# A change to a kernel

A Trainium2 kernel in raw Bass. Each change is traced through the code before it is run; then its result is given, and at the end why.

## The inputs

From the reference program:

~~~python
D_MODEL = 1024
BATCH = 1
SEQ = 512
DEPTH = 2
DEC_BATCH = 1
DEC_SEQ = 32
PAST_LEN = 256
CHUNK = 64
PLE_DIM = 256
EPS = 1e-6
GM_CHUNK = 128
GM_GROUPS = 8
GM_DIM = D_MODEL
GM_GDIM = GM_DIM // GM_GROUPS
SSM_HEADS = 16
SSM_HEAD_DIM = 64
SSM_DIM = SSM_HEADS * SSM_HEAD_DIM
SSM_GROUPS = 2
SSM_STATE = 128
SSM_CONV = 4
SSM_CONV_DIM = SSM_DIM + 2 * SSM_GROUPS * SSM_STATE
RET_HEADS = 8
RET_DK = 128
RET_DV = 256
RET_QK = RET_HEADS * RET_DK
RET_V = RET_HEADS * RET_DV
ROPE_BASE = 10000.0
D_FF = 2816
FFN_CONV = 3
IN0 = 2 * GM_DIM + SSM_DIM + SSM_CONV_DIM + SSM_HEADS
MIX0 = GM_DIM + SSM_DIM
IN1 = 2 * RET_QK + 2 * RET_V
SPLIT0 = (GM_DIM, 2 * GM_DIM, 2 * GM_DIM + SSM_DIM, 2 * GM_DIM + SSM_DIM + SSM_CONV_DIM)
SPLIT1 = (RET_QK, 2 * RET_QK, 2 * RET_QK + RET_V)
kernel_name = 'chunk_causal_gmlp_ssd_retention_convffn_step'
~~~

The reference program's inputs, by name, type and shape:

~~~text
x_prompt: float32 [1, 512, 1024]
x_sample: float32 [1, 32, 1024]
state_ssm_conv: float32 [1, 3, 1536]
state_ssm: float32 [1, 16, 64, 128]
state_ret: float32 [1, 8, 128, 256]
state_ffn_conv: float32 [2, 1, 2, 2816]
p_prompt: float32 [2, 1, 512, 256]
p_sample: float32 [2, 1, 32, 256]
norm_mix: float32 [2, 1024]
norm_ffn: float32 [2, 1024]
norm_ple: float32 [2, 1024]
norm_final: float32 [1024]
l0_w_in: float32 [1024, 4624]
gm_v_gain: float32 [1024]
gm_w_s: float32 [8, 128, 128]
gm_b_s: float32 [8, 128]
ssm_conv_w: float32 [4, 1536]
ssm_conv_b: float32 [1536]
ssm_dt_bias: float32 [16]
ssm_a_log: float32 [16]
ssm_d: float32 [16]
ssm_norm: float32 [1024]
l0_w_out: float32 [2048, 1024]
l1_w_in: float32 [1024, 6144]
ret_norm: float32 [2048]
l1_w_out: float32 [2048, 1024]
ffn_w_gate: float32 [2, 1024, 2816]
ffn_w_up: float32 [2, 1024, 2816]
ffn_conv_w: float32 [2, 3, 2816]
ffn_conv_b: float32 [2, 2816]
ffn_w_down: float32 [2, 2816, 1024]
ple_w_gate: float32 [2, 1024, 1024]
ple_w_proj: float32 [2, 256, 1024]
~~~

## The kernel

This version passes the check below. Parts that the changes do not touch are left out, as marked.

~~~python
import numpy as np
P = 128
TP, TS = 512, 32
T = TP + TS
HALF = 256
D = 1024
KD = D // P
D_FF = 2816
FT = D_FF // P
FFN_PARTS = (8, 8, 6)
GROUPS = 8
SH, SP_, SN = 16, 64, 128
XBC = (SH * SP_ + 2 * 2 * SN) // P
RH, RDK, RDV = 8, 128, 256
PAST = 256
CH = 128
NC = TP // CH
# ... lines 18 to 77 left out
def build(nc, A, O):
# ... lines 79 to 81 left out
    F = mybir.dt.float32
    R = mybir.dt.float32r
# ... lines 84 to 99 left out
    with ctx:
        def sb(name, cols, dt=F):
            return ctx.enter_context(nc.sbuf_tensor(name, [P, cols], dt))
        sems = {}
        def sem(name):
            if name not in sems:
                sems[name] = ctx.enter_context(nc.semaphore(name))
            return sems[name]
        x = sb("x", KD * T)
        op_hi, op_lo = [sb("op0_hi", KD * T, R)], [sb("op0_lo", KD * T, R)]
        early = nc.sbuf_base
# ... lines 111 to 117 stand in the diff
        SLAB = 8 * P
        w_raw = sb("w_raw", RING * SLAB)
        w_hi = sb("w_hi", RING * SLAB, R)
        w_lo = sb("w_lo", RING * SLAB, R)
        vec = sb("vec", NVEC)
        rstd = sb("rstd", T)
        ident = sb("ident", P)
# ... lines 125 to 130 stand in the diff
        ffn_state = sb("ffn_state", 2 * FT * 2)
        ffn_tail = sb("ffn_tail", 2 * FT * 4)
        head_rows = sb("head_rows", 3 * SH)
# ... lines 134 to 143 stand in the diff
            def take(self, n):
                v = arena[:, self.at:self.at + n]
                self.at += n
                assert self.at <= ARENA, self.at
                return v
        V_OVER = GROUPS * VT - KD * T
        bc_tok = arena[:, 0:512]
        NP_ = (NC + 1) * SH
        xbc = arena[:, V_OVER:V_OVER + XBC * T]
# ... lines 153 to 159 stand in the diff
        r = Region(temps)
        xpad = r.take(2 * (T + 6))
        conv = r.take(2 * (T + 3))
        w_spatial, bs_pad = r.take(D), r.take(D)
        dt_t = r.take(T)
        r = Region(temps)
        x_tok, xs, xsd, y_tok, mix = (r.take(n) for n in (D, D, D, D, 2 * 512))
        z_buf = arena[:, temps:temps + 2 * T]
        s_prompt, s_sample = r.take(D), r.take(D)
        (dt_b, da, cs, ecs, dte, etot, p_d) = (r.take(NP_) for _ in range(7))
        ms_v = ssq[:, 0:(NC + 1) * GROUPS]
# ... lines 171 to 182 left out
        dmat = r.take(RH * CH)
        qdec = r.take(RH * CH)
# ... lines 185 to 189 left out
        sc = r.take(NC * CH + TS)
# ... lines 191 to 195 left out
        proj = ctx.enter_context(nc.psum_tensor("proj", [P, 4, 512], F))
        Q = ctx.enter_context(nc.psum_tensor("Q", [P, 4, 512], F))
# ... lines 198 to 201 left out
        consts_in = sem("consts_in")
        stored = sem("stored")
        def part(buf, n, lo, size, pitch=T):
            if isinstance(n, int):
                return buf[:, n * pitch + lo:n * pitch + lo + size]
            return buf[:, ds((n * pitch + lo).v, size)]
# ... lines 208 to 211 left out
        def four(ap):
            return ap.rearrange("p (a b) -> p a b", a=4)
        def out_prompt(g, rows=P):
            q = g.mod(2)
            return proj[0:rows, 2 * q:2 * q + 2, 0:HALF]
        def out_sample(g, rows=P):
# ... lines 218 to 225 left out
        def slab(pe, ph, n, ops, ready=None, k0=0, ks=None):
# ... lines 227 to 231 left out
            for m in range(ph.m):
# ... lines 233 to 235 left out
                for k in ks:
                    if ready:
                        pe.wait_ge(ready[0], ready[1] + k)
                    lo = slot * SLAB + (k * ph.m + m) * P
                    passes = ((w_hi, op_hi[ops]), (w_hi, op_lo[ops]), (w_lo, op_hi[ops]))
                    for j, (w, o) in enumerate(passes):
                        for half in range(2):
                            size = HALF if half == 0 else HALF + TS
                            at = (k0 + k) * T + half * HALF
                            last = nc.tensor.matmul(proj[:, 2 * g.mod(2) + half, 0:size], w[:, lo:lo + P],
                                                    o[:, at:at + size], start=(k == 0 and j == 0),
                                                    stop=(k == ph.kt - 1 and j == 2))
                if ph.kt - 1 in ks:
                    last.then_inc(tile_done, 1)
        def mean_square(pe, name, free=()):
            pe.wait_ge(nsem("ssq"), ncount(name, "ssq", KD))
# ... lines 252 to 256 left out
        def split_high(act, s):
# ... lines 258 to 261 left out
            nc.scalar.activation(w_hi[:, c:c + width], w_raw[:, c:c + width], ACT.Copy).then_inc(w_hi_done, 1)
# ... lines 263 to 277 left out
        def act_root(act, name):
            act.wait_ge(nsem("ms"), ncount(name, "ms", 1))
            nc.scalar.activation(rstd_root[:, 0:HALF], Q[:, 2, 0:HALF], ACT.Sqrt, bias=eps[:, 0:1], scale=1.0 / D)
            nc.scalar.activation(rstd_root[:, HALF:T], Q[:, 3, 0:HALF + TS], ACT.Sqrt, bias=eps[:, 0:1],
                                 scale=1.0 / D).then_inc(nsem("root"), 1)
# ... lines 283 to 286 left out
        def act_operand(act, name, n, src):
            gain, ops = NORM[name]
            nc.scalar.activation(part(op_hi[ops], n, 0, T), src, ACT.Copy, scale=col(gain, n))\
# ... lines 290 to 294 left out
                act.wait_ge(nsem("ssq"), ncount(name, "ssq", n + -1))
            nc.scalar.activation(sq[:, q * T:(q + 1) * T], src, ACT.Square).then_inc(nsem("sq"), 1)
        def dve_operand(dve, name, n, src):
            gain, ops = NORM[name]
            dve.wait_ge(nsem("hi"), ncount(name, "hi", n + 1))
            nc.vector.scalar_tensor_tensor(out=part(op_lo[ops], n, 0, T), in0=src, scalar=col(gain, n),
                                           in1=part(op_hi[ops], n, 0, T), op0=ALU.mult, op1=ALU.subtract)\
                .then_inc(nsem("lo"), 1)
# ... lines 303 to 311 left out
                pool.wait_ge(nsem("ssq"), ncount(name, "ssq", n))
            nc.gpsimd.tensor_tensor(ssq[:, :], ssq[:, :], sq[:, q * T:(q + 1) * T], ALU.add)\
                .then_inc(nsem("ssq"), 1)
# ... lines 315 to 328 left out
        U_FIRST = 4
        WARM = 8
        V_SCALED = {1: (0, 1, 2), 3: (3, 4, 5), 4: (6, 7)}
        SSD_PIECES = ((1, 1, 5, 2, 2),) * NC + ((1, 1, 5, 2, 3),)
        SSD_MIXED = ((), (2,), (3,), (5,), (6,))
# ... lines 334 to 340 stand in the diff
                head("heads_a", At(1, 2, i), 0)
                head("heads_a", At(2, 2, i), 0)
            between()
            for h in (5, 6, 7):
# ... lines 345 to 348 left out
        def _(sp):
            def load(dst, src):
                sp.dma_start(dst, src).then_inc(consts_in, 16)
# ... lines 352 to 375 left out
            first(1)
            load(ones[:, :], A["ones"])
            load(ident[:, :], A["ident"])
            first(2)
# ... lines 380 to 386 stand in the diff
            sp.dma_start(s_sample, A["ssm_state"]).then_inc(sem("s_in_loaded"), 16)
            weights("v", RING)
            weights("u")
            for name in ("xbc", "outa", "z", "outb", "gu00"):
# ... lines 391 to 420 left out
        def _(pool):
            sub, mul = ALU.subtract, ALU.mult
# ... lines 423 to 431 left out
            pool.wait_ge(sem("wdt_hi"), 1)
            nc.gpsimd.tensor_tensor(w_dt_lo[:, :], w_dt[:, :], w_dt_hi[:, :], sub).then_inc(sem("wdt_lo"), 1)
            phase("v")
# ... lines 435 to 440 stand in the diff
                    pool.wait_ge(sem("y_turned"), 2 * p)
                c = NC if p == 0 else p - 1
                three = lambda b, n: b[0:rows, 0:n * SP_].rearrange("p (h q) -> p h q", h=n)
                nc.gpsimd.tensor_tensor(three(y_tok, SH), three(x_tok, SH),
                                        head_rows[0:rows, 2 * SH:3 * SH].unsqueeze(2).broadcast_to([rows, SH, SP_]),
                                        mul).then_inc(sem("y_skip"), 1)
                pool.wait_ge(sem("xs_done"), p + 1)
                if p:
                    pool.wait_ge(sem("st_mm"), 2 * p)
# ... lines 450 to 459 stand in the diff
            phase("outb", lambda n: pool_square(pool, "n_ffn0", n))
            for layer in range(2):
                if layer:
# ... lines 463 to 497 left out
        def _(act):
            def run(dst, src, f, signal=None, **kw):
                ins = nc.scalar.activation(dst, src, f, **kw)
                if signal:
                    ins.then_inc(sem(signal), 1)
                return ins
# ... lines 504 to 519 left out
            for k in range(KD):
                act.wait_ge(sem(f"x_in{k}"), 16)
                run(part(op_hi[0], k, 0, T), part(x, k, 0, T), ACT.Copy, scale=col("mix0", k)).then_inc(nsem("hi"), 1)
# ... lines 523 to 529 left out
            run(w_dt_hi[:, :], w_dt[:, :], ACT.Copy, "wdt_hi")
# ... lines 531 to 549 left out
            def ya_high(g):
                act.wait_ge(sem("gm_ya"), 2 * g + 2)
                run(part(op_hi[1], g, 0, T), ya[:, (g % 2) * T:(g % 2 + 1) * T], ACT.Copy, "gm_hi")
            for n in range(KD):
# ... lines 554 to 558 left out
                if n == 1:
                    act.wait_ge(sem("gm_sum"), GROUPS)
                    run(ms_v, ms_v, ACT.Sqrt, "gm_root", bias=eps[:, 0:1], scale=1.0 / P)
                    act.wait_ge(consts_in, 16 * N_CONSTS)
                    run(a_row[:, :], head_rows[:, SH:2 * SH], ACT.Exp)
                    act.wait_ge(sem("dt_bias"), 1)
# ... lines 565 to 570 stand in the diff
                    run(dte, dte, ACT.Exp)
                    run(etot, etot, ACT.Exp, "decays")
                if n == 5:
                    act.wait_ge(sem("gm_vn"), GROUPS)
                    tok = v_tok[0:TS, :].rearrange("p (g e) -> p g e", g=GROUPS)
                    act.dma_start(O["gm_v"].rearrange("p (g e) -> p g e", g=GROUPS), tok[:, :, TP:VT])\
                        .then_inc(sem("gm_v_out"), 16)
                if n > U_FIRST:
                    ya_high(n - U_FIRST - 1)
            def conv_first(n):
# ... lines 581 to 584 left out
                run(conv[:, q * (T + 3):(q + 1) * (T + 3)], xpad[:, at:at + T + 3], ACT.Identity, "x_tap",
                    bias=col("ssm_b", n), scale=col("ssm_w", n))
            def conv_out(n):
# ... lines 588 to 590 left out
                run(part(conv_tail, n, 0, 6, 6).rearrange("p (a b) -> p a b", a=2), tail[:, :, TS:TS + 3], ACT.Copy,
# ... lines 592 to 595 left out
            late = KD - U_FIRST
            for n in range(XBC):
                split_ahead(act, PH["xbc"], At(n))
                conv_first(n)
                if n <= GROUPS - late:
# ... lines 601 to 605 left out
            def chunk(p, rows):
# ... lines 607 to 611 left out
                run(x_tok[0:rows, 0:512], Q[0:rows, 0, :], ACT.Copy, "x_copied")
                act.wait_ge(sem("x_turned"), 3 * p + 2)
                run(x_tok[0:rows, 512:D], Q[0:rows, 1, :], ACT.Copy, "x_copied")
                act.wait_ge(sem("x_turned"), 3 * p + 3)
                q2 = Q[0:rows, 2, :]
                if rows == CH:
                    run(bc_tok[0:rows, :], q2, ACT.Copy, "x_copied")
                else:
                    run(bc_tok[0:rows, 0:256], q2[:, 0:256], ACT.Copy)
                    run(two(bc_tok[0:rows, 256:512])[:, :, 0:rows], two(q2[:, 256:512])[:, :, 0:rows], ACT.Copy,
# ... lines 622 to 651 left out
            for layer in range(2):
                if layer:
# ... lines 654 to 677 left out
                    def head(name, h, h0):
# ... lines 679 to 683 left out
                        last = not h.k and h.c == RH - 1
# ... lines 685 to 772 left out
        def _(pe):
            def mm(out, w, o, start=True, stop=True):
                return nc.tensor.matmul(out, w, o, start=start, stop=stop)
# ... lines 776 to 786 left out
            def v_turn(g):
                q = g % 2
                pe.wait_ge(sem("v_gelu"), g + 1)
                if g >= 2:
                    pe.wait_ge(sem("gm_sq"), g - 1)
                    pe.wait_ge(sem("v_gained"), g - 1)
# ... lines 793 to 795 left out
                for c in range(NC):
                    nc.tensor.transpose(Q[:, 2 * q, c * CH:(c + 1) * CH], v[:, c * CH:(c + 1) * CH], ident[:, :])
                nc.tensor.transpose(Q[0:TS, 2 * q + 1, 0:P], v[:, TP:T], ident[:, :]).then_inc(sem("v_turned"), 1)
            def first_slab():
                def one_pass(w, o, j, signal):
                    for k in range(KD):
                        if signal:
                            pe.wait_ge(signal, k + 1)
                        for half in range(2):
                            size = HALF if half == 0 else HALF + TS
                            at = k * T + half * HALF
                            last = mm(proj[:, half, 0:size], w[:, k * P:(k + 1) * P], o[:, at:at + size],
                                      start=(k == 0 and j == 0), stop=(k == KD - 1 and j == 2))
                    return last
                pe.wait_ge(sem("warm"), 1)
                for _ in range(WARM):
                    mm(Q[:, 3, 0:HALF], rstd[:, 0:P], rstd[:, 0:HALF])
                pe.wait_ge(w_hi_done, 1)
                one_pass(w_hi, op_hi[0], 0, nsem("hi"))
                one_pass(w_hi, op_lo[0], 1, nsem("lo"))
# ... lines 816 to 818 left out
            for n in range(KD):
# ... lines 820 to 823 left out
                if n == 1:
                    pe.wait_ge(consts_in, 16 * N_CONSTS)
# ... lines 826 to 830 left out
            pe.wait_ge(sem("wdt_lo"), 1)
            qd_ = DT_GROUP % 2
            for k in range(KD):
                for j, (w, o) in enumerate(((w_dt_hi, op_hi[0]), (w_dt_hi, op_lo[0]), (w_dt_lo, op_hi[0]))):
                    for half in range(2):
                        size = HALF + TS * half
                        at = k * T + half * HALF
                        last = mm(proj[0:SH, 2 * qd_ + half, 0:size], w[:, k * SH:(k + 1) * SH], o[:, at:at + size],
                                  start=(k == 0 and j == 0), stop=(k == KD - 1 and j == 2))
            last.then_inc(tile_done, 1)
            def spatial(g):
                pe.wait_ge(sem("gm_vn"), g + 1)
# ... lines 843 to 862 stand in the diff
                    v_turn(KD - 1)
                elif n == 1:
                    pe.wait_ge(tile_read, DT_GROUP + 1)
                    pe.wait_ge(sem("gm_sq"), KD - 1)
                    pe.wait_ge(sem("v_gained"), KD - 1)
                    for c in range(NC + 1):
                        rows = CH if c < NC else TS
                        last = nc.tensor.transpose(Q[0:rows, 0, c * SH:(c + 1) * SH], dt_t[0:SH, c * CH:c * CH + rows],
# ... lines 871 to 880 stand in the diff
                    cs_sums()
            for n in range(XBC):
                slab(pe, PH["xbc"], At(n), 0)
                if KD - U_FIRST + n < GROUPS:
                    spatial(KD - U_FIRST + n)
            slab(pe, PH["outa"], At(0), 1, (sem("gm_lo"), 1))
# ... lines 887 to 891 left out
            def chunk(p, rows):
                c = NC if p == 0 else p - 1
                cols = lambda f: xbc[:, f * T + c * CH:f * T + c * CH + rows]
                state = s_sample if p == 0 else s_prompt
                hc = c * SH
                if p == 0:
                    pe.wait_ge(sem("x_silu"), XBC)
                    pe.wait_ge(sem("gm_ya"), 2 * GROUPS)
                else:
                    pe.wait_ge(sem("y_stored"), 2 * p)
                for half in range(2):
                    for f in range(4):
                        last = nc.tensor.transpose(Q[0:rows, half, f * P:(f + 1) * P], cols(4 * half + f), ident[:, :])
                    last.then_inc(sem("x_turned"), 1)
# ... lines 906 to 909 left out
                for g in range(2):
                    last = mm(Q[0:rows, 2, 256 + g * P:256 + g * P + rows], cols(8 + g), cols(10 + g))
                last.then_inc(sem("x_turned"), 1)
                def rows_of_cs(b):
                    if b == 1:
# ... lines 915 to 926 stand in the diff
                        pe.wait_ge(sem("x_copied"), 3 * p + 2)
                    for j in range(4):
                        h = 4 * b + j
                        m = mix[0:rows, (b % 2) * 512 + j * P:(b % 2) * 512 + j * P + rows]
                        last = mm(Q[0:rows, b // 2, (h % 8) * SP_:(h % 8 + 1) * SP_], m,
                                  xs[0:rows, h * SP_:(h + 1) * SP_])
                    last.then_inc(sem("y_mm"), 1)
# ... lines 934 to 947 left out
                for g in range(2):
                    mm(Q[0:rows, 2 + g, :], cols(10 + g), state[:, g * 512:(g + 1) * 512]).then_inc(sem("y_off"), 1)
                pe.wait_ge(sem("xsd_done"), p + 1)
                for g in range(2):
                    pe.wait_ge(sem("y_scaled"), 2 * p + g + 1)
                    mm(Q[:, 2 + g, :], bc_tok[0:rows, g * P:(g + 1) * P], xsd[0:rows, g * 512:(g + 1) * 512])\
                        .then_inc(sem("st_mm"), 1)
                between(SSD_PIECES[p][3])
                for half in range(2):
                    pe.wait_ge(sem("y_full"), 2 * p + half + 1)
                    for f in range(4):
                        last = nc.tensor.transpose(Q[:, half, f * P:f * P + rows],
                                                   y_tok[0:rows, (4 * half + f) * P:(4 * half + f + 1) * P],
                                                   ident[0:rows, 0:rows])
                    last.then_inc(sem("y_turned"), 1)
                between(SSD_PIECES[p][4])
            for p in range(NC + 1):
                chunk(p, TS if p == 0 else CH)
            assert done[0] == KD * KD
            phase("z", 0)
            phase("outb", 1, (nsem("lo"), ncount("n_yb", "lo", 1)), hook=norm("n_yb"))
            for layer in range(2):
                if layer:
                    def turn1(h):
                        pe.wait_ge(sem("r_kq"), (h * 2 + 2).v)
                        pe.wait_ge(sem("r_mix"), (h * 4 + 1).v)
                        for c in range(NC):
                            t = slice(c * CH, (c + 1) * CH)
                            last = mm(Q[:, 0, t], k_t[:, t], q_t[:, t])
                        last.then_inc(sem("r_scores"), 1)
                        mm(Q[0:TS, 1, 0:TS], k_t[:, TP:T], q_t[:, TP:T])
                        nc.tensor.transpose(Q[0:TS, 1, P:2 * P], k_t[:, TP:T], ident[:, :])
                        for c in range(NC):
                            t = slice(c * CH, (c + 1) * CH)
                            last = nc.tensor.transpose(Q[:, 2, t], k_t[:, t], ident[:, :])
                        last.then_inc(sem("r_kturn"), 1)
                    def turn2(h):
# ... lines 985 to 989 left out
                        for e in range(2):
                            last = nc.tensor.transpose(Q[0:TS, 1, e * P:(e + 1) * P], v_t[:, e * T + TP:(e + 1) * T],
                                                       ident[:, :])
                        last.then_inc(sem("r_vturn"), 1)
                    def turn3(h):
# ... lines 995 to 1000 left out
                        mm(Q[:, 1, 0:RDV], k_tok[0:TS, NC * RDK:], rv_tok[0:TS, NC * RDV:]).then_inc(sem("r_kv"), 1)
                    def turn4(h):
# ... lines 1003 to 1010 left out
                        mm(out, qd[:, TP:T], s_in, start=False).then_inc(sem("r_y"), 1)
                    def turn5(h):
# ... lines 1013 to 1017 left out
                        for e in range(2):
                            at = NC * RDV + e * P
                            last = nc.tensor.transpose(Q[:, 1, e * TS:(e + 1) * TS], yn[0:TS, at:at + P],
                                                       ident[0:TS, 0:TS])
                        last.then_inc(sem("r_yturn"), 1)
                    turns = (turn1, turn2, turn3, turn4, turn5)
                    def head(name, h, h0):
                        n = (h + -h0) * 6
                        first = not h.k and h.c == 0
                        last = not h.k and h.c == RH - 1
                        for r_ in range(6):
# ... lines 1029 to 1036 left out
                            slab(pe, PH[name], n + r_, 1, (nsem("lo"), ncount("n_mix1", "lo", 1)) if first and r_ == 0 else None)
# ... lines 1038 to 1056 left out
                for part_, nt in enumerate(FFN_PARTS):
                    if part_ == 0:
                        phase(f"gu{layer}0", 1 - HID[layer], (nsem("lo"), ncount(LAYER[layer], "lo", 1)), hook=norm(LAYER[layer]))
# ... lines 1060 to 1066 left out
                phase(f"gate{layer}", 1 - HID[layer], (nsem("lo"), ncount(PLE[layer], "lo", 1)))
            mean_square(pe, "n_out")
        def retention_dve(dve, scaled, add_to_x, group):
            add, sub, mul = ALU.add, ALU.subtract, ALU.mult
            tt = nc.vector.tensor_tensor
            stt = nc.vector.scalar_tensor_tensor
# ... lines 1073 to 1078 left out
            def turn1(h):
                over = lambda b: b.unsqueeze(1).broadcast_to([P, NC, CH])
                dve.wait_ge(sem("r_scores"), (h + 1).v)
                tt(four(sc[:, 0:TP]), four(Q[:, 0, :]), over(table(dmat, h)), mul).then_inc(sem("r_scd"), 1)
                tt(four(qd[:, 0:TP]), four(q_t[:, 0:TP]), over(table(qdec, h)), mul).then_inc(sem("r_scd"), 1)
# ... lines 1084 to 1103 left out
            def turn4(h):
# ... lines 1105 to 1121 left out
                for c in range(NC + 1):
                    rows = CH if c < NC else TS
                    nc.vector.tensor_scalar(yn[0:rows, c * RDV:(c + 1) * RDV], y(c), mv[0:rows, 2 * c:2 * c + 1],
                                            sd[0:rows, c:c + 1], sub, mul).then_inc(sem("r_norm"), 1)
# ... lines 1126 to 1147 left out
            def head(name, h, h0):
# ... lines 1149 to 1152 left out
                last = not h.k and h.c == RH - 1
# ... lines 1154 to 1174 left out
            def last(n):
# ... lines 1176 to 1179 left out
        def _(dve):
            add, sub, mul = ALU.add, ALU.subtract, ALU.mult
            tt = nc.vector.tensor_tensor
            stt = nc.vector.scalar_tensor_tensor
# ... lines 1184 to 1214 left out
                    dve.wait_ge(nsem("ssq"), k)
                tt(ssq[:, :], ssq[:, :], sq[:, q * T:(q + 1) * T], add).then_inc(nsem("ssq"), 1)
# ... lines 1217 to 1223 left out
            def v_gain(g):
# ... lines 1225 to 1230 left out
                tt(four(v_tok[:, at:at + TP]), four(Q[:, 2 * q, :]), gain.unsqueeze(1).broadcast_to([P, NC, P]), mul)
                tt(v_tok[0:TS, at + TP:at + VT], Q[0:TS, 2 * q + 1, 0:P], gain[0:TS, :], mul)\
                    .then_inc(sem("v_gained"), 1)
            def v_sum(g):
                q = g % 2
                c0 = g * (NC + 1)
                nc.vector.tensor_reduce(ms_v[:, c0:c0 + NC], four(v_sq[:, q * VT:q * VT + TP]), AX.X, add)
# ... lines 1238 to 1245 left out
            scaled(At(DT_GROUP), lambda c, w: dt_t[0:SH, c:c + w], rows=SH)
            steps = [0]
            def link(ins):
                steps[0] += 1
                ins.then_inc(sem("dt_steps"), 1)
                dve.wait_ge(sem("dt_steps"), steps[0])
            n_ = NC * SH
            by_head = lambda b: b.rearrange("p (c h) -> p c h", h=SH)
            spread = lambda row: row.unsqueeze(1).broadcast_to([P, NC + 1, SH])
            def dt_bias():
                link(nc.vector.memset(dt_b, 0.0))
                dve.wait_ge(sem("dt_turned"), 1)
                dve.wait_ge(consts_in, 16 * N_CONSTS)
                nc.vector.tensor_copy(dt_b[:, 0:n_], Q[:, 0, 0:n_])
                link(nc.vector.tensor_copy(dt_b[0:TS, n_:], Q[0:TS, 0, n_:NP_]))
                tt(by_head(dt_b), by_head(dt_b), spread(head_rows[:, 0:SH]), add).then_inc(sem("dt_bias"), 1)
            def dt_softplus():
                dve.wait_ge(sem("dt_exp"), 1)
                link(nc.vector.tensor_scalar(p_c, p_b, 2.0, None, add))
                link(nc.vector.reciprocal(p_c, p_c))
                link(tt(p_c, p_c, p_b, mul))
                link(tt(p_d, p_c, p_c, mul))
                link(nc.vector.tensor_scalar(p_a, p_d, 1.0 / 17, 1.0 / 15, mul, add))
                for k in (13, 11, 9, 7, 5, 3):
                    link(tt(p_a, p_a, p_d, mul))
                    link(nc.vector.tensor_scalar(p_a, p_a, 1.0 / k, None, add))
                link(tt(p_a, p_a, p_d, mul))
                link(stt(out=p_a, in0=p_a, scalar=1.0, in1=p_c, op0=add, op1=mul))
# ... lines 1274 to 1279 stand in the diff
                dve.wait_ge(sem("cs_mm"), 1)
# ... lines 1281 to 1286 stand in the diff
                v = four(v_tok[:, at:at + TP])
                tt(v, v, ms_v[:, c0:c0 + NC].unsqueeze(2).broadcast_to([P, NC, P]), mul)
                v = v_tok[0:TS, at + TP:at + VT]
                nc.vector.tensor_scalar(v, v, ms_v[0:TS, c0 + NC:c0 + NC + 1], None, mul).then_inc(sem("gm_vn"), 1)
            def ya_out(g):
                dve.wait_ge(sem("gm_s"), g + 1)
                dve.wait_ge(sem("u_gelu"), g + 1)
                if g >= 2:
                    dve.wait_ge(sem("gm_lo"), g - 1)
# ... lines 1296 to 1299 left out
            def ya_low(g):
                dve.wait_ge(sem("gm_hi"), g + 1)
                tt(part(op_lo[1], g, 0, T), ya[:, (g % 2) * T:(g % 2 + 1) * T], part(op_hi[1], g, 0, T), sub)\
                    .then_inc(sem("gm_lo"), 1)
            for n in range(KD):
                scaled(group("u", n), lambda c, w: part(u_g, n, c, w))
                if n == 0:
                    v_gain(KD - 2)
                    v_sum(KD - 2)
                    dve.wait_ge(sem("gm_in"), 32)
                    nc.vector.memset(w_spatial.rearrange("p (g i) -> p g i", g=GROUPS)[64:128, :, 0:64], 0.0)\
# ... lines 1311 to 1314 left out
                    dt_bias()
                    dve.wait_ge(sem("gm_root"), 1)
                    nc.vector.reciprocal(ms_v, ms_v).then_inc(sem("gm_rms"), 1)
                    dve.wait_ge(sem("gm_rms"), 1)
# ... lines 1319 to 1324 stand in the diff
                    ya_out(n - U_FIRST)
                if n == U_FIRST:
                    dt_sums()
                if n == U_FIRST + 1:
                    dve.wait_ge(sem("gm_v_out"), 16)
                if n > U_FIRST:
                    ya_low(n - U_FIRST - 1)
            for q in range(2):
                nc.vector.memset(xpad[:, q * (T + 6):q * (T + 6) + 3], 0.0)
            late = KD - U_FIRST
            for n in range(XBC):
# ... lines 1336 to 1343 left out
                if late + n < GROUPS:
# ... lines 1345 to 1348 left out
                for tap in range(1, 4):
                    dve.wait_ge(sem("x_steps"), n * 5 + 1 + tap)
                    stt(out=acc, in0=xpad[:, at + tap:at + tap + T + 3], scalar=col("ssm_w", n + tap * XBC), in1=acc,
                        op0=mul, op1=add).then_inc(sem("x_steps"), 1)
                if late + n <= GROUPS:
# ... lines 1354 to 1357 left out
            def chunk(p, rows):
# ... lines 1359 to 1361 left out
                per_head = lambda b, h0, nh, rows: b[0:rows, c * SH + h0:c * SH + h0 + nh].unsqueeze(2)\
                    .broadcast_to([rows, nh, SP_])
# ... lines 1364 to 1366 left out
                tt(heads3(xs), heads3(x_tok), per_head(dt_b, 0, SH, rows), mul).then_inc(sem("xs_done"), 1)
                def segments(b):
                    dve.wait_ge(sem("cs_rows"), 4 * p + b + 1)
                    if b >= 2:
                        dve.wait_ge(sem("y_mm"), 4 * p + b - 1)
                    elif p:
                        dve.wait_ge(sem("y_mm"), 4 * p - 1 + b)
# ... lines 1374 to 1380 stand in the diff
                    dve.wait_ge(sem("decayed"), 4 * p + b + 1)
                    dve.wait_ge(sem("x_copied"), 3 * p + 3)
                    m = four(mix[0:rows, (b % 2) * 512:(b % 2 + 1) * 512])[:, :, 0:rows]
                    cb = bc_tok[0:rows, 256 + (b // 2) * P:256 + (b // 2) * P + rows]
                    tt(m, m, cb.unsqueeze(1).broadcast_to([rows, 4, rows]), mul).then_inc(sem("mixed"), 1)
# ... lines 1386 to 1398 left out
                for g in range(2):
                    half = slice(g * 512, (g + 1) * 512)
# ... lines 1401 to 1403 left out
                for g in range(2):
                    half = slice(g * 512, (g + 1) * 512)
# ... lines 1406 to 1412 left out
                for g in range(2):
                    dve.wait_ge(sem("st_mm"), 2 * p + g + 1)
                    dve.wait_ge(sem("s_new"), 4 * p + g + 1)
                    half = slice(g * 512, (g + 1) * 512)
# ... lines 1417 to 1419 left out
            for p in range(NC + 1):
                chunk(p, TS if p == 0 else CH)
# ... lines 1422 to 1521 left out
def kernel(**inputs):
# ... lines 1523 to 1536 left out
    arrays = {}
# ... lines 1538 to 1540 left out
    arrays["w_xbc"] = slabs(w0[:, 3 * D:3 * D + XBC * P], 8)
    arrays["w_dt"] = w0[:, 3 * D + XBC * P:].reshape(KD, P, SH).transpose(1, 0, 2).reshape(P, -1)
    arrays["w_outa"], arrays["w_outb"] = slabs(a["l0_w_out"][0:D], 8), slabs(a["l0_w_out"][D:], 8)
    q, k, v, g = (slabs(w, 8) for w in (w1[:, 0:D], w1[:, D:2 * D], w1[:, 2 * D:4 * D], w1[:, 4 * D:6 * D]))
    heads = np.concatenate([k.reshape(RH, 1, P, -1), q.reshape(RH, 1, P, -1), v.reshape(RH, 2, P, -1),
                            g.reshape(RH, 2, P, -1)], 1)
    arrays["w_heads_a"], arrays["w_heads_b"] = heads[0:5].reshape(30, P, -1), heads[5:8].reshape(18, P, -1)
    arrays["w_ret_a"], arrays["w_ret_b"] = slabs(a["l1_w_out"][0:D], 8), slabs(a["l1_w_out"][D:], 8)
    for layer in range(2):
        off = 0
        for part, nt in enumerate(FFN_PARTS):
            cols = slice(off * P, (off + nt) * P)
            both = np.stack([slabs(a["ffn_w_gate"][layer][:, cols], 8), slabs(a["ffn_w_up"][layer][:, cols], 8)], 1)
            arrays[f"w_gu{layer}{part}"] = both.reshape(2 * nt, P, -1)
            arrays[f"w_down{layer}{part}"] = slabs(a["ffn_w_down"][layer][cols], nt)
            off += nt
        arrays[f"w_pp{layer}"] = slabs(a["ple_w_proj"][layer], 2, 2)
        arrays[f"w_gate{layer}"] = slabs(a["ple_w_gate"][layer], 8)
    f32 = np.float32
    t = np.arange(CH)
    lg = np.log(1.0 - 2.0 ** (-5.0 - np.arange(RH)))
    diff = t[None, :] - t[:, None]
    dmat = np.where(diff[None] >= 0, np.exp(lg[:, None, None] * np.maximum(diff, 0)[None]), 0.0)
    arrays["dmat"] = dmat.transpose(1, 0, 2).reshape(P, -1).astype(f32)
    qdec = np.exp(lg[:, None] * (t + 1.0)).reshape(1, -1)
    arrays["qdec"] = np.broadcast_to(qdec, (P, RH * CH)).astype(f32)
    pos = np.concatenate([np.arange(TP), PAST + np.arange(TS)]).astype(f32)
    inv = f32(10000.0) ** (-np.arange(RDK // 2, dtype=f32) / f32(RDK // 2))
    ang = inv[:, None] * pos[None, :]
    cos, sin = np.cos(ang), np.sin(ang)
    cos, sin = np.concatenate([cos, cos]), np.concatenate([-sin, sin])
    scale = f32(RDK) ** f32(-0.5)
    arrays["cos_q"], arrays["sin_q"] = cos.astype(f32), sin.astype(f32)
    arrays["cos_k"], arrays["sin_k"] = (cos * scale).astype(f32), (sin * scale).astype(f32)
    arrays["ident"] = np.eye(P, dtype=f32)
    arrays["ones"] = np.ones((P, P), f32)
    arrays["tri"] = (t[:, None] <= t[None, :]).astype(f32)
    arrays["neg"] = np.where(t[:, None] <= t[None, :], 0.0, -3e38).astype(f32)
    kdec = np.exp(lg[None, :] * (CH - 1.0 - t)[:, None])
    kdec_s = np.exp(lg[None, :] * (TS - 1.0 - np.minimum(t, TS - 1))[:, None])
    g_chunk = np.broadcast_to(np.exp(lg * CH), (P, RH))
    g_sample = np.broadcast_to(np.exp(lg * TS), (P, RH))
    arrays["vec"] = np.concatenate(
# ... lines 1584 to 1587 left out
        + [m.astype(f32) for m in (kdec, kdec_s, g_chunk, g_sample)], 1)
    arrays["x"] = tokens(a["x_prompt"][0], a["x_sample"][0])
    arrays["p"] = np.concatenate([tokens(a["p_prompt"][i, 0], a["p_sample"][i, 0]) for i in range(2)], 1)
    rows = np.concatenate([a["ssm_dt_bias"], a["ssm_a_log"], a["ssm_d"]])
    arrays["head_rows"] = np.broadcast_to(rows[None], (P, 3 * SH))
    arrays["conv_state"] = a["state_ssm_conv"][0].reshape(3, XBC, P).transpose(2, 1, 0).reshape(P, -1)
# ... lines 1594 to 1600 stand in the diff
    outs = {"y": (P, KD * T), "conv_tail": (P, XBC * 6), "ssm_prompt": (P, D), "ssm_sample": (P, D),
            "ret_prompt": (RH, RDK, RDV), "ret_sample": (RH, RDK, RDV), "ffn_tail": (P, 2 * FT * 4), "gm_v": (TS, D)}
    nc = bacc.Bacc("TRN2", target_bir_lowering=False, num_devices=1)
    A = {n: nc.dram_tensor("in_" + n, v.shape, mybir.dt.float32, kind="ExternalInput").ap() for n, v in arrays.items()}
    O = {n: nc.dram_tensor("out_" + n, s, mybir.dt.float32, kind="ExternalOutput").ap() for n, s in outs.items()}
    build(nc, A, O)
    r = run_bass_kernel_spmd(nc, [{"in_" + n: v for n, v in arrays.items()}], core_ids=[0]).results[0]
    o = {n: r["out_" + n] for n in outs}
    y = o["y"].reshape(P, KD, T).transpose(2, 1, 0).reshape(T, D)
    tail = o["conv_tail"].reshape(P, XBC, 2, 3).transpose(2, 3, 1, 0).reshape(2, 1, 3, XBC * P)
    ssm = [o[n].T.reshape(1, SH, SP_, SN) for n in ("ssm_prompt", "ssm_sample")]
    ffn = o["ffn_tail"].reshape(P, 2, FT, 2, 2).transpose(3, 1, 4, 2, 0).reshape(2, 2, 1, 2, D_FF)
    c = np.ascontiguousarray
    return (c(y[None, 0:TP]), c(y[None, TP:]), c(tail[0]), c(tail[1]), c(ssm[0]), c(ssm[1]),
            c(o["ret_prompt"][None]), c(o["ret_sample"][None]), c(ffn[0]), c(ffn[1]), c(o["gm_v"][None]))
~~~

## The check

Each version is built for the chip and then run in the instruction-level simulator with its race detector on. The run must end, and the outputs must be finite and agree with the reference within bounds. A version can fail by a data race, a semaphore race, a deadlock, NaN or inf, wrong values, a read of memory that it has not written, or a refusal by the build. The simulator fills memory that was never written with NaN and refuses most reads of bytes that still belong to an earlier tile.

## Change 1, to the kernel above

~~~diff
--- before.py
+++ after.py
@@ -111,7 +111,9 @@
         op_hi.append(sb("op1_hi", KD * T, R))
         op_lo.append(sb("op1_lo", KD * T, R))
         ARENA = 15200
+        arena_at = nc.sbuf_base
         arena = sb("arena", ARENA)
+        ssq_at = nc.sbuf_base
         ssq = sb("ssq", T)
         u_g = nc.alloc_sbuf_tensor_at("u_g", [P, KD * T], F, offset=early)
         v_tok = nc.alloc_sbuf_tensor_at("v_tok", [P, GROUPS * VT], F, offset=early + 4 * KD * T)
@@ -125,6 +127,7 @@
         ones = sb("ones", P)
         tri = sb("tri", P)
         neg = sb("neg", P)
+        sq_at = nc.sbuf_base
         sq = sb("sq", 2 * T)
         eps = sb("eps", 1)
         token = sb("token", 2)
@@ -134,10 +137,16 @@
         a_row = sb("a_row", SH)
         conv_state = sb("conv_state", XBC * 3)
         conv_tail = sb("conv_tail", XBC * 6)
+        w_dt_at = nc.sbuf_base
         w_dt = sb("w_dt", 8 * SH)
         w_dt_hi = sb("w_dt_hi", 8 * SH, R)
         w_dt_lo = sb("w_dt_lo", 8 * SH, R)
+        pick = sb("pick", 8)
+        pick_r = sb("pick_r", 4, R)
         rstd_root = sq[:, 0:T]
+        cs_t = nc.alloc_sbuf_tensor_at("cs_t", [P, T], R, offset=ssq_at)
+        cs_b = nc.alloc_sbuf_tensor_at("cs_b", [P, 2 * 512], R, offset=sq_at)
+        ones_r = nc.alloc_sbuf_tensor_at("ones_r", [P, P], R, offset=w_dt_at)
         class Region:
             def __init__(self, at=0):
                 self.at = at
@@ -153,7 +162,9 @@
         r = Region(V_OVER)
         v_buf = r.take(2 * T)
         v_sq = r.take(2 * VT)
+        bias_r = nc.alloc_sbuf_tensor_at("bias_r", [P, D], R, offset=arena_at + 4 * r.at)
         gain_rows = r.take(D)
+        da_3 = arena[:, r.at:r.at + 3 * NP_]
         p_a, p_b, p_c = (r.take(NP_) for _ in range(3))
         assert r.at <= V_OVER + XBC * T
         temps = V_OVER + XBC * T
@@ -334,7 +345,8 @@
         SSD_END = ((1,), (), (4,), (), (7,))
         LAYER = ("n_ffn0", "n_ffn1")
         PLE = ("n_ple0", "n_ple1")
-        N_CONSTS = 7
+        N_CONSTS = 8
+        HL = 3 * SH
         def heads(eng, head, between, drain=None):
             head("heads_a", At(0), 0)
             with eng.Fori(0, 2) as i:
@@ -380,7 +392,7 @@
             first(3)
             sp.dma_start(gain_rows, A["gain_rows"]).then_inc(sem("gain_in"), 16)
             for dst, name in ((tri, "tri"), (neg, "neg"), (head_rows, "head_rows"), (conv_state, "conv_state"),
-                              (ffn_state, "ffn_state")):
+                              (ffn_state, "ffn_state"), (pick, "pick")):
                 load(dst[:, :], A[name])
             for dst, name in ((w_spatial, "w_spatial"), (bs_pad, "bs_pad")):
                 sp.dma_start(dst, A[name]).then_inc(sem("gm_in"), 16)
@@ -435,6 +447,18 @@
             phase("u")
             phase("xbc")
             low_ahead(pool, PH["outa"], At(0))
+            def by_block(p, rows):
+                c = NC if p == 0 else p - 1
+                if p >= 2:
+                    pool.wait_ge(sem("cs_rows"), 4 * (p - 1))
+                out = cs_b[0:HL, (p % 2) * 512:(p % 2) * 512 + 4 * rows].rearrange("p (j t) -> p j t", j=4)
+                nc.gpsimd.tensor_tensor(out, cs_t[0:HL, c * CH:c * CH + rows].unsqueeze(1).broadcast_to([HL, 4, rows]),
+                                        pick[0:HL, 0:4].unsqueeze(2).broadcast_to([HL, 4, rows]), mul)\
+                    .then_inc(sem("by_block"), 1)
+            pool.wait_ge(sem("cs_split"), 1)
+            pool.wait_ge(consts_in, 16 * N_CONSTS)
+            pool.wait_ge(sem("gm_lo"), GROUPS)
+            by_block(0, TS)
             def chunk(p, rows):
                 pool.wait_ge(sem("x_copied"), 3 * p + 3)
                 if p:
@@ -450,10 +474,13 @@
                 nc.gpsimd.tensor_tensor(three(xsd, SH), three(xs, SH),
                                         dte[0:rows, c * SH:(c + 1) * SH].unsqueeze(2).broadcast_to([rows, SH, SP_]),
                                         mul).then_inc(sem("xsd_done"), 1)
+                if p < NC:
+                    by_block(p + 1, CH)
             for p in range(NC + 1):
                 chunk(p, TS if p == 0 else CH)
                 for n in SSD_MIXED[p] + SSD_END[p]:
                     low_ahead(pool, PH["outa"], At(n))
+            pool.wait_ge(sem("by_block"), NC + 1)
             pool_squares(pool, "n_yb", "n_in")
             phase("z", lambda n: pool_square(pool, "n_yb", n))
             pool_squares(pool, "n_ffn0", "n_yb")
@@ -565,6 +592,18 @@
                     run(p_a, dt_b, ACT.Abs, "dt_abs")
                     act.wait_ge(sem("dt_abs"), 1)
                     run(p_b, p_a, ACT.Exp, "dt_exp", scale=-1.0)
+                if n == 2:
+                    act.wait_ge(sem("gm_in"), 32)
+                    act.wait_ge(sem("v_gained"), GROUPS)
+                    run(bias_r[0:64, :], bs_pad[0:64, :], ACT.Copy, "bias_hi")
+                    act.wait_ge(sem("wdt_lo"), 1)
+                    run(ones_r[0:64, :], ones[0:64, :], ACT.Copy, "ones_set")
+                    run(pick_r[0:HL, :], pick[0:HL, 4:8], ACT.Copy, "ones_set")
+                if n == U_FIRST:
+                    act.wait_ge(sem("cs_mm"), 1)
+                    run(cs_t[0:HL, 0:TP], Q[0:HL, 3, :], ACT.Copy, "cs_hi")
+                    act.wait_ge(sem("cs_copied"), 1)
+                    run(cs_t[0:HL, TP:T], Q[0:HL, 2, 256:256 + TS], ACT.Copy, "cs_hi")
                 if n == 5:
                     act.wait_ge(sem("cs_copied"), 1)
                     run(ecs, cs, ACT.Exp)
@@ -843,20 +882,25 @@
                 if g >= 2:
                     pe.wait_ge(sem("gm_ya"), 2 * g - 2)
                 q = 2 * (g % 2)
-                bias = bs_pad[:, g * P:(g + 1) * P]
+                bias = bias_r[0:64, g * P:(g + 1) * P]
+                mm(Q[:, q, :], ones_r[0:64, :], bias.unsqueeze(1).broadcast_to([64, NC, P]), stop=False)
                 for c in range(NC):
                     at = g * VT + c * P
-                    mm(Q[:, q, c * CH:(c + 1) * CH], ones[:, :], bias, stop=False)
                     mm(Q[:, q, c * CH:(c + 1) * CH], v_tok[:, at:at + P], w_spatial[:, g * P:(g + 1) * P], start=False,
-                       stop=True)
-                mm(Q[:, q + 1, 0:TS], ones[:, :], bias[:, 0:TS], stop=False)
+                       stop=(c == NC - 1))
+                mm(Q[:, q + 1, 0:TS], ones_r[0:64, :], bias[:, 0:TS], stop=False)
                 mm(Q[:, q + 1, 0:TS], v_tok[:, g * VT + TP:(g + 1) * VT], w_spatial[:, g * P:g * P + TS],
                    start=False).then_inc(sem("gm_s"), 1)
             def cs_sums():
                 pe.wait_ge(sem("da_done"), 1)
                 mm(Q[:, 2, 0:NP_], tri[:, :], da)
                 mm(Q[:, 2, 128:128 + NC * SH], ones[:, :], da[:, 0:NC * SH])
-                mm(Q[:, 2, 128 + NC * SH:128 + NP_], ones[0:TS, :], da[0:TS, NC * SH:NP_]).then_inc(sem("cs_mm"), 1)
+                mm(Q[:, 2, 128 + NC * SH:128 + NP_], ones[0:TS, :], da[0:TS, NC * SH:NP_])
+                for c in range(NC + 1):
+                    rows = CH if c < NC else TS
+                    out = Q[0:HL, 3, c * CH:(c + 1) * CH] if c < NC else Q[0:HL, 2, 256:256 + TS]
+                    last = mm(out, da_3[0:rows, c * HL:(c + 1) * HL], tri[0:rows, 0:rows])
+                last.then_inc(sem("cs_mm"), 1)
             for n in range(KD):
                 slab(pe, PH["u"], At(n), 0)
                 if n == 0:
@@ -871,10 +915,12 @@
                                                    ident[0:SH, 0:SH])
                     last.then_inc(sem("dt_turned"), 1)
                 if n == U_FIRST:
+                    pe.wait_ge(sem("bias_lo"), 1)
+                    pe.wait_ge(sem("ones_set"), 2)
                     pe.wait_ge(sem("gm_mask"), 1)
                     pe.wait_ge(sem("v_padded"), 2)
                 if n == U_FIRST + 1:
-                    pe.wait_ge(sem("cs_copied"), 1)
+                    pe.wait_ge(sem("cs_split"), 1)
                 if n >= U_FIRST:
                     spatial(n - U_FIRST)
                 if n == U_FIRST:
@@ -915,12 +961,11 @@
                         pe.wait_ge(sem("x_copied"), 3 * p + 3)
                     elif b >= 2:
                         pe.wait_ge(sem("seg_done"), 16 * p + 4 * (b - 1))
-                    bank = 3 - b % 2
-                    for j in range(4):
-                        h = hc + 4 * b + j
-                        last = mm(Q[0:rows, bank, j * P:j * P + rows], da[0:rows, h:h + 1].broadcast_to([rows, rows]),
-                                  tri[0:rows, 0:rows])
-                    last.then_inc(sem("cs_rows"), 1)
+                    if b == 0:
+                        pe.wait_ge(sem("by_block"), p + 1)
+                    at = (p % 2) * 512
+                    mm(Q[0:rows, 3 - b % 2, 0:4 * rows], pick_r[0:HL, b:b + 1].broadcast_to([HL, rows]),
+                       cs_b[0:HL, at:at + 4 * rows]).then_inc(sem("cs_rows"), 1)
                 def diagonal(b):
                     pe.wait_ge(sem("mixed"), 4 * p + b + 1)
                     if b == 0:
@@ -1274,6 +1319,8 @@
                 link(nc.vector.tensor_scalar(dt_b, dt_b, 0.0, None, ALU.max))
                 link(stt(out=dt_b, in0=p_a, scalar=2.0, in1=dt_b, op0=mul, op1=add))
                 link(stt(out=by_head(da), in0=by_head(dt_b), scalar=-1.0, in1=spread(a_row[:, :]), op0=mul, op1=mul))
+                link(nc.vector.tensor_copy(da_3.rearrange("p (c r h) -> p c r h", r=3, h=SH),
+                                           by_head(da).unsqueeze(2).broadcast_to([P, NC + 1, 3, SH])))
                 nc.vector.memset(da[32:64, n_:], 0.0)
                 nc.vector.memset(da[64:128, n_:], 0.0).then_inc(sem("da_done"), 1)
             def dt_sums():
@@ -1281,6 +1328,11 @@
                 link(nc.vector.tensor_copy(cs, Q[:, 2, 0:NP_]))
                 nc.vector.tensor_copy(etot, Q[:, 2, 128:128 + NP_])
                 tt(dte, Q[:, 2, 128:128 + NP_], cs, sub).then_inc(sem("cs_copied"), 1)
+                lo = slice(2 * SH, HL)
+                dve.wait_ge(sem("cs_hi"), 1)
+                tt(cs_t[lo, 0:TP], Q[lo, 3, :], cs_t[lo, 0:TP], sub)
+                dve.wait_ge(sem("cs_hi"), 2)
+                tt(cs_t[lo, TP:T], Q[lo, 2, 256:256 + TS], cs_t[lo, TP:T], sub).then_inc(sem("cs_split"), 1)
             def v_scale(g):
                 at, c0 = g * VT, g * (NC + 1)
                 dve.wait_ge(sem("v_gained"), g + 1)
@@ -1319,6 +1371,8 @@
                 elif n == 2:
                     dt_softplus()
                     nc.vector.memset(s_prompt, 0.0).then_inc(sem("s_zero"), 1)
+                    dve.wait_ge(sem("bias_hi"), 1)
+                    tt(bias_r[32:64, :], bs_pad[32:64, :], bias_r[32:64, :], sub).then_inc(sem("bias_lo"), 1)
                 for g in V_SCALED.get(n, ()):
                     v_scale(g)
                 if n >= U_FIRST:
@@ -1374,7 +1428,7 @@
                     for j in range(4):
                         h = c * SH + 4 * b + j
                         at = (b % 2) * 512 + j * P
-                        stt(out=mix[0:rows, at:at + rows], in0=Q[0:rows, 3 - b % 2, j * P:j * P + rows],
+                        stt(out=mix[0:rows, at:at + rows], in0=Q[0:rows, 3 - b % 2, j * rows:(j + 1) * rows],
                             scalar=cs[0:rows, h:h + 1], in1=neg[0:rows, 0:rows], op0=sub, op1=ALU.min)\
                             .then_inc(sem("seg_done"), 1)
                 def mixed(b):
@@ -1594,7 +1648,11 @@
     arrays["ffn_state"] = a["state_ffn_conv"][:, 0].reshape(2, 2, FT, P).transpose(3, 0, 2, 1).reshape(P, -1)
     arrays["gain_rows"] = np.broadcast_to(a["gm_v_gain"][None], (P, D))
     arrays["w_spatial"] = a["gm_w_s"].transpose(2, 0, 1).reshape(P, -1)
-    arrays["bs_pad"] = np.concatenate([a["gm_b_s"].reshape(1, -1), np.zeros((P - 1, D), f32)])
+    arrays["bs_pad"] = np.zeros((P, D), f32)
+    arrays["bs_pad"][0] = arrays["bs_pad"][32] = a["gm_b_s"].reshape(-1)
+    row, four = np.arange(P)[:, None], np.arange(4)[None, :]
+    used = (row < SH) | ((row >= 2 * SH) & (row < 3 * SH))
+    arrays["pick"] = np.concatenate([used & (row % 4 == four), used & (row % SH // 4 == four)], 1).astype(f32)
     arrays["ssm_state"] = a["state_ssm"][0].reshape(SH * SP_, SN).T
     arrays["ret_state"] = a["state_ret"][0]
     arrays = {n: np.ascontiguousarray(v) for n, v in arrays.items()}
~~~

### Trace

1. Hunks in order.
- a. Records `arena_at`, `ssq_at`, `sq_at`, `w_dt_at`.
- b. New `pick` (8 columns, F) and `pick_r` (4, R). New float32r aliases: `cs_t` over `ssq`, `cs_b` over `sq`, `ones_r` over `w_dt`.
- c. `bias_r` (R) over `gain_rows`; `da_3` spans `p_a, p_b, p_c`.
- d. `N_CONSTS` 7 to 8, `HL = 48`, one more load on `consts_in`.
- e. Pool: `by_block` writes `cs_b`; semaphores `by_block`, `cs_rows`, `cs_split`, `gm_lo`.
- f. ACT: writes `bias_r`, `ones_r`, `pick_r` at n == 2; `cs_t` from Q banks 3 and 2 at n == 4.
- g. PE `spatial`: the bias comes from one broadcast matmul. `cs_sums`: five more matmuls.
- h. PE waits: `bias_lo`, `ones_set`; `cs_copied` becomes `cs_split`.
- i. `rows_of_cs`: one matmul from `pick_r` and `cs_b`.
- j. DVE: copy into `da_3`, low half of `cs_t`, low half of `bias_r`, pitch `j * rows`.
- k. Host: `bs_pad` rows 0 and 32, `pick`.

2. Counts and sizes. The load tuple grows by one and `N_CONSTS` by one, so `16 * 8` is met only when all loads land. `cs_b` takes 1024 of the 1088 columns of `sq`; `cs_t` takes T = 544; `ones_r` takes 128 = `8 * SH`; `da_3` takes 3 × 80 = 240. All fit, and growth is 12 columns.

3. `ones_r` over `w_dt`. Readers of `w_dt` are ACT's `wdt_hi` copy and the Pool subtract, which waits `wdt_hi` and then raises `wdt_lo`. `act.wait_ge(sem("wdt_lo"), 1)` closes both. PE reads `ones_r` and `pick_r` after `ones_set` 2.

4. `bias_r` over `gain_rows`. Only DVE's `v_gain` is shown using `gain`; ACT waits `v_gained` 8 and `gm_in` 32. Rows 0:64 get the rounded value, DVE waits `bias_hi` and turns rows 32:64 into the remainder, PE waits `bias_lo`. Both DVE inputs start at partition 32. The sum over 64 rows is hi (row 0) plus lo (row 32).

5. Accumulation in `spatial`. The first matmul has `start=True` over all 512 columns of bank q, the four that follow have `start=False` on their 128 columns and add. Output size 4 × 128 equals one bank. No second start clears the bits.

6. `da_3`. The copy follows linked steps, the last reader of `p_a` and `p_c` among them; ACT's write of `p_b` came before `dt_exp`. The copy is itself linked before the two `da` memsets. For c = 4, PE reads `da_3[0:32, 192:240]` with `tri[0:32, 0:32]`, so the unzeroed rows are not read. `da_done` follows.

7. Values in `cs_sums` and `rows_of_cs`. `out[m, t]` is the sum over k ≤ t of `da_3[k, m]`: three copies of 16 heads on rows 0:48. Rows 32:48 become the remainder. `by_block` keeps head r in block j where `r % 4 == j`; `pick_r` column b picks `r % 16 // 4 == b`; rows 16:32 are zero in both. For b = 2, j = 1 rows 9 and 41 add up to head 9 = 4b + j. With rows = 32 the output is columns 0:128, read at `j * rows`. The starts in bank 2 clear bits only, and nothing accumulates there.

8. Is bank 3 free for `cs_sums`? It runs after `spatial(0)`, which uses banks 0 and 1. The last earlier use of bank 3 is `v_turn(7)`; `spatial(0)` waits `gm_vn` 1, raised at DVE n == 1. The DVE lines placing `v_gain(7)` and the ACT squares are left out. `spatial(1)` rewrites banks 2 and 3 after `cs_split`, which follows both `cs_hi` waits. Closed on the printed lines.

9. Bank collisions at n == 4. ACT reads bank 3 after `cs_mm` while DVE reads bank 2; ACT waits `cs_copied` before bank 2; DVE waits `cs_hi` 1 before bank 3 and `cs_hi` 2 before bank 2. While DVE reads bank 3, ACT is on bank 2. No pair shares a bank. No cycle: `cs_mm` needs `da_done` (DVE n == 2), `cs_copied` needs `cs_mm`.

10. `cs_t` over `ssq`: who last used those bytes? `ms_v = ssq[:, 0:(NC + 1) * GROUPS]` is columns 0:40, and `v_scale(g)` reads `ms_v[:, c0:c0 + NC]` with `c0 = g * 5`. `V_SCALED` has `4: (6, 7)`. At DVE n == 4 the order is `v_scale(6)`, `v_scale(7)`, `ya_out(0)`, `dt_sums()`.

11. Is ACT's write `cs_t[0:48, 0:512]` ordered after `v_scale(6)` and `(7)`, which read columns 30:40? Its printed wait is `cs_mm` 1. PE raises `cs_mm` after `slab(u, 4)`, `spatial(0)` (`gm_vn` 1) and `da_done`. `gm_vn` 1 covers only `v_scale(0)`. The slab alternates `proj` by `g.mod(2)`, so slab 4 needs at most the read of tile 2; tile 4 cannot be read before it exists, and DVE's `v_scale(6)` comes after `scaled` of tile 4. PE therefore cannot know of `v_scale(6)`.

12. ACT's own waits at the head of trip n == 4 are left out. The most they can cover is DVE's `scaled` of tile 4, the input of `u_gelu`, which precedes `v_scale(6)`. The wait `gm_vn` ≥ 8 stands at `if n == 5`, after the write. `cs_copied` would cover it, but it guards only the second copy, into columns 512:544. The write to columns 30:40 on partitions 0:48 and the DVE reads are unordered; if ACT wins, the scale factors of groups 6 and 7 are replaced by cumulative sums.

13. `cs_b` over `sq`. `by_block(0)` waits `cs_split` and `gm_lo` 8; the definition of `ya` is left out. Slot p % 2: p = 2 waits `cs_rows` 4, p = 4 waits 12, the readers of the chunk two back. PE waits `by_block` p + 1. `by_block(p + 1)` follows `xsd` of chunk p and needs only chunk p − 1, so no cycle. The guards on later writes to `ssq` in `pool_squares` are left out.

14. Removed code. The four matmuls of `rows_of_cs` carried no waits, and `cs_rows` still rises once per b. `cs_split` follows `cs_copied` on DVE, so the replaced wait loses nothing.

15. Legality. Pool touches SBUF only; each DVE instruction has at most one PSUM input. Whether a stride-0 float32r operand is accepted by a matmul, the Trainium skill does not say.

16. Weighing. The build shows no printed violation. The first fault is step 12: ACT's write of `cs_t` against DVE's reads of `ms_v`, unordered on every schedule. The missing order is the certain part. The forecast is a data race.

Verdict before the run: it fails with a data race (chance of passing: 12 in 100).

### Result

The version failed with a data race.

~~~text
RaceCondition: Single-core race (core 0)
WRITE(cs_t_51) without proper synchronization with prior op READ(ssq) which is DVE instruction #130, but this WRITE is only synchronized with DVE instructions through #128.
Prior Instruction I-13808 : DVE TensorScalarPtr out=[dt.float32@v_tok_50_set+4352:[[5120, 32], [1, 128]]] in=[dt.float32@v_tok_50_set+4352:[[5120, 32], [1, 128]], dt.float32@ssq_set+34:[[544, 32], [1, 1]]] op0=AluOpType.mult reverse0=False op1=AluOpType.bypass reverse1=False apply_transpose=False is_tensor_scalar_addr=False is_scalar_tensor_tensor=False is_tensor_tensor_scan=False negate_second_output=False  update:S[gm_vn]++1
Current Instruction I-1837 : ACT Activation wait:S[cs_mm]>=1 out=[dt.float32r@cs_t_51_set:[[544, 48], [1, 512]]] in=[dt.float32@Q_set+1536:[[2048, 48], [1, 512]], 0, 1, 0] func=ActivationFunctionType.Copy  update:S[cs_hi]++1
~~~

## Trying a fix

Steps 10 to 12 found this. `ssq_set+34` is `c0 + NC` for g = 6, the sample row of `v_scale(6)`; ACT's `cs_t` write waits only `cs_mm`. A repair must order it after every `v_scale`: ACT waits `gm_vn` at `GROUPS`.

~~~diff
--- before.py
+++ after.py
@@ -601,4 +601,5 @@
                     run(pick_r[0:HL, :], pick[0:HL, 4:8], ACT.Copy, "ones_set")
                 if n == U_FIRST:
+                    act.wait_ge(sem("gm_vn"), GROUPS)
                     act.wait_ge(sem("cs_mm"), 1)
                     run(cs_t[0:HL, 0:TP], Q[0:HL, 3, :], ACT.Copy, "cs_hi")
~~~

The eighth `gm_vn` follows `v_scale(7)`, the last shown reader of `ms_v`, so the write into `ssq` comes after both reads. DVE reaches it before `ya_out(0)` and `dt_sums()`, hence before any `cs_hi` wait, so no cycle appears. No count or space changes. What remains is a second fault that the first hid, most likely in the reuse of `sq` or `ssq` behind left-out lines, or in rounding. A pass is likelier. Chance of passing: 80 in 100.

The patched version passed the check.

The patched version passed in the simulator; it was not run on a chip. The wait cures the fault: the eighth `gm_vn` comes from the last instruction of `v_scale(7)`. "ACT's `cs_t` write waits only `cs_mm`" holds for the printed lines; waits at the trip's head are left out. Given up is ACT's first copy overlapping `v_scale(6)` and `v_scale(7)`. Waiting `cs_copied` before that copy would also cover the reads.

## Why change 1 failed

A write through an alias must be ordered after the last read and the last write of the same bytes under the old name. The rule comes from the code and the message. The earlier kernel had the same reads but no `cs_t` over those bytes.

The Trainium skill, "Trainium Architecture — The Big Picture", says engines are ordered only by semaphores, so on a chip ACT can overwrite the factors of groups 6 and 7 first (not run).

The trace in hindsight. Steps 10 to 12 decided it. Step 12 bounded ACT's left-out waits by argument, and the message, with #128 against #130, agrees. Steps 8 and 13 rested on left-out lines: the place of `v_gain(7)`, the definition of `ya`, the guards in `pool_squares`. The patched version keeps those lines and passes, so the checker has no objection there. It also shows that the build and the simulator accept the stride-0 float32r operands of step 15.

To carry over. When a new tensor is placed at the offset of an existing one, list every view of the old tensor and find the last read and the last write of the shared bytes on each engine, by loop trip. Check that the first write to those bytes under the new name is ordered after them, by a wait of its own or through a chain of waits, or, for accesses of the same engine, by an explicit drain. Check any later use of the old name against the new one in the same way.
